# A change to a kernel

A Trainium2 kernel in Tile. Each change is traced through the code before it is run; then its result is given, and at the end why.

## The inputs

From the reference program:

~~~python
D_MODEL = 1024
BATCH = 1
SEQ = 256
DEPTH = 2
CHUNK = 64
HEAD_DIM = 64
EPS = 1e-6
ATTN_HEADS = 8
ATTN_WIDTH = ATTN_HEADS * HEAD_DIM
LEFT_CHUNKS = 8
BAND_CHUNKS = LEFT_CHUNKS + 1
BAND_LEN = BAND_CHUNKS * CHUNK
MAX_REL = 128
REL_TABLE = MAX_REL + CHUNK
SSM_WIDTH = D_MODEL // 4
SSM_GROUP = 16
SSM_GROUPS = SSM_WIDTH // SSM_GROUP
SSM_STATE = 64
DT_MIN = 1e-3
DT_MAX = 1e-1
RET_HEADS = 4
RET_WIDTH = RET_HEADS * HEAD_DIM
ROPE_BASE = 10000.0
MIX_WIDTH = ATTN_WIDTH + SSM_WIDTH + RET_WIDTH
IN_WIDTH = 3 * ATTN_WIDTH + SSM_WIDTH + 4 * RET_WIDTH
N_GROUPS = 4
EXPERTS_PER_GROUP = 8
N_EXPERTS = N_GROUPS * EXPERTS_PER_GROUP
TOP_K = 2
EXPERT_FF = 256
kernel_name = "hybrid_streaming_encoder_hmoe"
~~~

The reference program's inputs, by name, type and shape:

~~~text
x: float32 [1, 256, 1024]
c: float32 [1, 1024]
norm1_g: float32 [2, 1024]
norm2_g: float32 [2, 1024]
w_ada: float32 [2, 1024, 6144]
b_ada: float32 [2, 6144]
w_in: float32 [2, 1024, 2816]
attn_rel_bias: float32 [2, 8, 192]
ssm_a_re: float32 [2, 16, 64]
ssm_a_im: float32 [2, 16, 64]
ssm_log_dt: float32 [2, 16]
ssm_b_re: float32 [2, 16, 64, 16]
ssm_b_im: float32 [2, 16, 64, 16]
ssm_c_re: float32 [2, 16, 16, 64]
ssm_c_im: float32 [2, 16, 16, 64]
ssm_d: float32 [2, 256]
ssm_w_glu: float32 [2, 256, 256]
ssm_b_glu: float32 [2, 256]
ret_gn_g: float32 [2, 256]
w_out: float32 [2, 1024, 1024]
moe_w_group: float32 [2, 1024, 4]
moe_b_group: float32 [2, 4]
moe_w_expert: float32 [2, 1024, 32]
moe_b_expert: float32 [2, 32]
moe_w_gate: float32 [2, 32, 1024, 256]
moe_w_up: float32 [2, 32, 1024, 256]
moe_w_down: float32 [2, 32, 256, 1024]
final_g: float32 [1024]
~~~

## The kernel

This version passes the check below. Parts that the changes do not touch are left out, as marked.

~~~python
import collections
import contextlib
import numpy as np
import concourse.bacc as bacc
import concourse.bass as bass
import concourse.tile as tile
from concourse import mybir
from concourse.bass_utils import run_bass_kernel_spmd
F32 = mybir.dt.float32
F32R = mybir.dt.float32r
BF16 = mybir.dt.bfloat16
I32 = mybir.dt.int32
# ... lines 13 to 15 left out
L = 2
# ... lines 17 to 39 left out
def body(tc, I, O):
    nc = tc.nc
    V, G, A, PE, SP = nc.vector, nc.gpsimd, nc.scalar, nc.tensor, nc.sync
    with tc.tile_pool(name="cp", bufs=1) as cp, tc.tile_pool(name="ring", bufs=NW) as ring, \
            tc.tile_pool(name="pp", bufs=2, space=bass.MemoryType.PSUM) as pp:
# ... lines 45 to 60 left out
        def sb(shape, tag, dt=F32):
            name, a, b = now
            return (a if tag in FIRST[name] else b).tile(shape, dt, name=nm(tag), tag=tag, bufs=BUFS[name].get(tag, 1))
        def tagged(tag):
            return lambda shape, dt=F32: sb(shape, tag, dt)
        b4, b2, y2, b1_ = (tagged(t) for t in ("b4", "b2", "y2", "b1"))
# ... lines 67 to 70 left out
        def ps(tag):
            return pp.tile([128, 512], F32, name=nm(tag), tag=tag, bufs=2)
# ... lines 73 to 82 left out
        def load_wout(l, j):
            t = ring.tile([128, 2048], F32, name=nm("w"), tag="w")
            SP.dma_start(t.rearrange("p (k n) -> p k n", k=2),
                         I["w_out"][l, j * 256:(j + 1) * 256].rearrange("(k p) n -> p k n", p=128))
            return t
        turn = [0]
        def wslot():
            i = turn[0] % (NW + NW2 + NW3)
            turn[0] += 1
# ... lines 92 to 96 left out
        def load_gu(l, e, h):
            t = wslot()
            src = I["wgu"][l, e, h] if isinstance(e, int) else I["wgu"][l, bass.ds(e, 1), h].rearrange("o p n -> (o p) n")
            SP.dma_start(t, src)
            return t.rearrange("p (k n) -> p k n", k=4)
        def load_wd(l, e):
            t = wslot().rearrange("p (f n) -> p f n", f=2)
            src = I["moe_w_down"][l, e] if isinstance(e, int) else \
                I["moe_w_down"][l, bass.ds(e, 1)].rearrange("o r n -> (o r) n")
            SP.dma_start(t, src.rearrange("(f p) n -> p f n", p=128))
            return t.rearrange("p f (h n) -> p f h n", h=2)
        def part_gu(l, e, k):
            t = y2([128, 512])
            o = k % 4 * 512
            A.dma_start(t, I["wgu"][l, e, k // 4][:, o:o + 512])
            return t
        def part_wd(l, e, f, h):
            t = y2([128, 512])
            A.dma_start(t, I["moe_w_down"][l, e, f * 128:(f + 1) * 128, h * 512:(h + 1) * 512])
            return t
        cst = cp.tile([128, NCST], F32, name="cst")
        A.dma_start(cst, I["cst"])
        ada0 = [load_ada(0, 0, k) for k in range(8)]
        x = cp.tile([128, 2, 1024], F32, name="x")
        A.dma_start(x, I["x"].rearrange("o (t p) d -> p (o t) d", p=128))
        par, prb = {}, {}
        def load_par(l, eng):
            par[l] = sb([128, NPAR], "par")
            eng.dma_start(par[l], I["par"][l])
        def load_prb(l, eng):
            prb[l] = cp.tile([128, NPRB], F32, name=f"prb{l}", tag="prb")
            eng.dma_start(prb[l], I["prb"][l])
# ... lines 129 to 131 left out
        def Pm(l, n):
            if n in PRB:
                return prb[l][:, PRB[n][0]:PRB[n][1]]
            if n in PAR:
                return par[l][:, PAR[n][0]:PAR[n][1]]
            w = (CST[n][1] - CST[n][0]) // L
            return cst[:, CST[n][0] + l * w:CST[n][0] + (l + 1) * w]
        ident = C("ident")
        mhalf = cp.tile([128, 4], F32, name="mhalf")
        G.memset(mhalf, -0.5)
        ones_bf = cp.tile([128, 128], BF16, name="ones_bf")
        G.memset(ones_bf, 1.0)
# ... lines 144 to 146 left out
        A.activation(th, C("c"), AF.Tanh, scale=0.5)
        c1 = cp.tile([128, 8], F32, name="cc1")
        V.scalar_tensor_tensor(c1, th, 1.0, C("c"), op0=ALU.add, op1=ALU.mult)
        V.tensor_scalar(c1, c1, 0.5, None, op0=ALU.mult)
# ... lines 151 to 155 left out
        def ada(l, g, wt):
            acc = ps("ac")
# ... lines 158 to 161 left out
        def ada_slot(l, j):
            g, k = 1 + j // 8, j % 8
            if k == 0:
                ada_acc[l, g] = ps("ac")
            acc = ada_acc[l, g]
            w = ahead.pop((l, "ada", j), None) or load_ada(l, g, k)
# ... lines 168 to 170 left out
        def ada_row(acc):
            row = y2([128, 512])
            A.activation(row, acc, AF.Copy)
            return row
        def ada_finish(l, g, row):
            tp = ps("tr")
            for f in range(4):
                PE.transpose(tp[:, f * 128:(f + 1) * 128], row[:, f * 128:(f + 1) * 128], ident)
            V.tensor_tensor(modT[l][:, g * 16:(g + 1) * 16].rearrange("p (t f) -> p t f", t=4),
                            tp.rearrange("p (f t r) -> p t f r", f=4, t=4)[:, :, :, 0],
                            Pm(l, "bada")[:, g * 16:(g + 1) * 16].rearrange("p (t f) -> p t f", t=4), op=ALU.add)
        def mod(l, i):
            return modT[l][:, i * 8:(i + 1) * 8]
        def gate_row(l, i, dst, h):
            along(mod(l, i), dst, h)
        def along(v, dst, h):
            p = ps("tr")
# ... lines 188 to 190 left out
            A.activation(dst[:, h * 512:(h + 1) * 512], p, AF.Copy)
        def rsqrt(v, w, tag):
            y = sb([128, w], tag + "y")
            G.tensor_tensor(y, v, mhalf[:, :w], op=ALU.pow)
# ... lines 195 to 212 left out
        def rms(dst):
            r = rms_scale(dst[:, 0, 0:512])
            V.tensor_scalar(dst[:, 0], x[:, 0], r[:, 0:1], None, op0=ALU.mult)
            A.activation(dst[:, 1], x[:, 1], AF.Copy, scale=r[:, 1:2])
        def round_(dst, src, scale):
            MAGIC = 12582912.0
            V.tensor_scalar(dst, src, scale, MAGIC, op0=ALU.mult, op1=ALU.add)
            V.tensor_scalar(dst, dst, -MAGIC, None, op0=ALU.add)
# ... lines 221 to 253 left out
        def mod2pi(dst, src, n):
            round_(n, src, 1.0 / TWO_PI)
            V.scalar_tensor_tensor(dst, n, -C1, src, op0=ALU.mult, op1=ALU.add)
            V.scalar_tensor_tensor(dst, n, -C2, dst, op0=ALU.mult, op1=ALU.add)
            V.scalar_tensor_tensor(dst, n, -C3, dst, op0=ALU.mult, op1=ALU.add)
            V.tensor_scalar(dst, dst, PI, -PI, op0=ALU.min, op1=ALU.max)
        def sincos(sn, cs, ang, half, neg=False):
            A.activation(sn, ang, AF.Sin, scale=(-1.0 if neg else 1.0))
            A.activation(half, ang, AF.Sin, scale=0.5)
# ... lines 263 to 271 left out
        def s5_prep():
            ldt = C("ldt")
            _, dt = expm1(ldt, 16, "e1")
            live = sb([128, 16], "live")
# ... lines 276 to 278 left out
            V.tensor_tensor(zr, C("are"), dt, op=ALU.mult)
# ... lines 280 to 297 left out
            V.tensor_tensor(m2, C("are"), C("are"), op=ALU.mult)
# ... lines 299 to 302 left out
            V.tensor_tensor(t, nr, C("are"), op=ALU.mult)
# ... lines 304 to 306 left out
            V.tensor_tensor(t, ni, C("are"), op=ALU.mult)
            V.tensor_tensor(t2, nr, C("aim"), op=ALU.mult)
            V.tensor_tensor(t, t, t2, op=ALU.subtract)
# ... lines 310 to 316 left out
            for src, tc_, ts_ in ((ph, fine_c, fine_s), (ph16, crs_c, crs_s)):
                ang = b1_([128, 16, 16])
                red = b1_([128, 16, 16])
                nn = b1_([128, 16, 16])
# ... lines 321 to 323 left out
        def s5_layer_prep(l):
            bt = []
            bre = Pm(l, "bre").rearrange("p (t c) -> p t c", t=8)
            bim = Pm(l, "bim").rearrange("p (t c) -> p t c", t=8)
            cr = co_re[:, l * 8:(l + 1) * 8].unsqueeze(2).to_broadcast([128, 8, 32])
            ci = co_im[:, l * 8:(l + 1) * 8].unsqueeze(2).to_broadcast([128, 8, 32])
            for q in range(2):
                b1 = b1_([128, 8, 32])
                b2 = b1_([128, 8, 32])
                V.tensor_tensor(b1, bre, (cr, ci)[q], op=ALU.mult)
                V.tensor_tensor(b2, bim, (ci, cr)[q], op=ALU.mult)
                V.tensor_tensor(b1, b1, b2, op=(ALU.subtract, ALU.add)[q])
                z = sb([128, 2, 128], "bT")
                p = ps("tr")
                b1f = b1.rearrange("p t c -> p (t c)")
                for h in range(2):
                    PE.transpose(p[:, h * 128:(h + 1) * 128], b1f[:, h * 128:(h + 1) * 128], ident)
                A.activation(z.rearrange("p h s -> p (h s)"), p[:, 0:256], AF.Copy)
                bt.append(z)
            ncim = b1_([128, 256])
# ... lines 344 to 350 stand in the diff
                q = l * 8 + st
                E = E_[st] = b2([128, 2, 256])
                t1 = b1_([128, 16, 16])
                t2 = b1_([128, 16, 16])
                fc = fine_c[:, q, None, :].to_broadcast([128, 16, 16])
                fs = fine_s[:, q, None, :].to_broadcast([128, 16, 16])
                gc = crs_c[:, q, :].unsqueeze(2).to_broadcast([128, 16, 16])
# ... lines 358 to 360 left out
                G.tensor_tensor(t1, gc, fc, op=ALU.mult)
                G.tensor_tensor(t2, gs, fs, op=ALU.mult)
                G.tensor_tensor(Ec, t1, t2, op=ALU.subtract)
                G.tensor_tensor(t1, gc, fs, op=ALU.mult)
                G.tensor_tensor(t2, gs, fc, op=ALU.mult)
                G.tensor_tensor(Es, t1, t2, op=ALU.add)
            def inner(st0):
                bus = [ps("sc").rearrange("p (h s) -> p h s", h=2) for _ in range(2)]
                for c in range(2):
                    for i, bu in enumerate(bus):
                        o, h = 32 * ((st0 + i) % 4), st0 // 4
                        PE.matmul(bu[:, c], prep[0][c][o:o + 32, h, :], uT[o:o + 32, h, :], start=True, stop=True,
                                  tile_position=(o, 0))
                for i, bu in enumerate(bus):
                    scan(st0 + i, bu)
            def scan(st, bu):
                q = l * 8 + st
                E = E_.pop(st)
# ... lines 379 to 382 left out
                V.tensor_tensor(m1[:, 0], m1[:, 0], m2[:, 1], op=ALU.subtract)
# ... lines 384 to 392 left out
                z_[st] = z1, z2
            def outer(h):
                if h == 0:
                    end["y"] = ps("ac").rearrange("p (h s) -> p h s", h=2)
                for i in range(4):
                    for j in range(4):
                        st = 4 * h + j
                        z1, z2 = z_[st]
                        w = (Pm(l, "cre"), Pm(l, "cre"), prep[1], Pm(l, "cim"))[i][:, st * 32:st * 32 + 32]
# ... lines 402 to 406 left out
            def finish():
                v = b2([128, 2, 256])
                for h in range(2):
                    V.scalar_tensor_tensor(v[:, h], uT[:, h], Pm(l, "dskip")[:, h:h + 1], end["y"][:, h],
# ... lines 411 to 415 left out
                A.activation(t, t, AF.Tanh, scale=0.7978845608028654)
# ... lines 417 to 421 left out
            def glu():
                v, t, tf, vf = end["v"]
                zp = ps("sc").rearrange("p (h s) -> p h s", h=2)
                wg = Pm(l, "wglu").rearrange("p (k n) -> p k n", k=2)
                for f in range(2):
                    for k in range(2):
                        PE.matmul(zp[:, f], wg[:, k, f * 128:(f + 1) * 128], v[:, k], start=(k == 0), stop=(k == 1))
                for f in range(2):
                    A.activation(t[:, f], zp[:, f], AF.Tanh, bias=prep[2][:, f:f + 1])
                V.scalar_tensor_tensor(tf, tf, 1.0, vf, op0=ALU.add, op1=ALU.mult)
                A.activation(yT[0][:, 4:6, :], t, AF.Copy)
                G.tensor_tensor(yT[1][:, 4:6, :], t, yT[0][:, 4:6, :].bitcast(F32), op=ALU.subtract)
            return tables, inner, outer, finish, glu
        def attention(l, qT, kT, v, bias, yT):
            s_, p_ = {}, {}
            def scores(hp):
                scs = [ps("sc") for _ in range(2)]
                for a, b, q0, k1 in ((0, 256, 128, 256), (256, 384, 0, 128)):
                    for j, sc in enumerate(scs):
                        o = slice(64 * j, 64 * j + 64)
                        PE.matmul(sc[:, a:b], qT[o, hp, q0:q0 + 128], kT[o, hp, 0:k1], start=True, stop=True,
                                  tile_position=(64 * j, 0))
                for j, sc in enumerate(scs):
                    softmax(2 * hp + j, sc)
            def softmax(h, sc):
                s = s_[h] = y2([128, 512])
                mx = sb([128, 2], "mx")
                sm = sb([128, 2], "smx")
                V.tensor_tensor_reduce(s[:, 0:256], sc[:, 0:256], bias[h // 4][:, h % 4, :], -1.0, 3e38,
                                       op0=ALU.add, op1=ALU.min, accum_out=mx[:, 0:1])
                V.tensor_tensor_reduce(s[:, 256:384], sc[:, 256:384], bias[h // 4][:, h % 4, 128:256], -1.0, 3e38,
                                       op0=ALU.add, op1=ALU.min, accum_out=mx[:, 1:2])
                A.activation(s[:, 0:256], s[:, 0:256], AF.Exp, bias=mx[:, 0:1], scale=-1.0, accum_out=sm[:, 0:1])
                A.activation(s[:, 256:384], s[:, 256:384], AF.Exp, bias=mx[:, 1:2], scale=-1.0, accum_out=sm[:, 1:2])
                V.reciprocal(sm, sm)
                A.activation(s[:, 0:256], s[:, 0:256], AF.Copy, scale=sm[:, 0:1])
                A.activation(s[:, 256:384], s[:, 256:384], AF.Copy, scale=sm[:, 1:2])
            def turn(h):
                s = s_.pop(h)
                tp = ps("tr")
                PE.transpose(tp[:, 0:128], s[:, 256:384], ident)
                PE.transpose(tp[:, 128:256], s[:, 0:128], ident)
                PE.transpose(tp[:, 256:384], s[:, 128:256], ident)
# ... lines 465 to 471 stand in the diff
                        o, hc = 64 * j, slice((2 * hp + j) * 64, (2 * hp + j) * 64 + 64)
                        q, k = ((slice(0, 256), slice(0, 256)), (slice(128, 256), slice(256, 384)))[t]
                        PE.matmul(op[o:o + 64, q], v[:, t, hc], pT[j][:, k], start=(t == 0), stop=(t == 1),
                                  tile_position=(0, o), skip_group_check=True)
# ... lines 476 to 482 stand in the diff
            def start():
                T_["q"], T_["k"] = (y2([128, 2, 256]) for _ in range(2))
                T_["s"] = [y2([128, 512])[:, 0:384] for _ in range(4)]
            def rope(t):
                a = T_["a", t] = y2([128, 16, 32])
                b = y2([128, 8, 2, 32])
                qv = qkr[:, t].rearrange("p (h f) -> p h f", f=32)
                qv2 = qkr[:, t].rearrange("p (h j f) -> p h j f", j=2, f=32)
# ... lines 491 to 495 left out
                V.tensor_tensor(av[:, :, 0, :], av[:, :, 0, :], b[:, :, 0, :], op=ALU.subtract)
                V.tensor_tensor(av[:, :, 1, :], av[:, :, 1, :], b[:, :, 1, :], op=ALU.add)
            def turn(t):
                af = T_.pop(("a", t)).rearrange("p h f -> p (h f)")
                tp = ps("tr")
                for c in range(4):
                    PE.transpose(tp[:, c * 128:(c + 1) * 128], af[:, c * 128:(c + 1) * 128], ident)
                tk = slice(t * 128, (t + 1) * 128)
                for i, n in enumerate("qk"):
                    A.activation(T_[n][:, :, tk], tp[:, i * 256:(i + 1) * 256].rearrange("p (c s) -> p c s", c=2), AF.Copy)
            def scores(c):
                scs = [ps("sc") for _ in range(2)]
                kTr, qTr = T_["k"], T_["q"]
                for a, b, k0, q0 in ((0, 256, 0, 0), (256, 384, 128, 128)):
                    for j, sc in enumerate(scs):
                        o = slice(64 * j, 64 * j + 64)
                        PE.matmul(sc[:, a:b], kTr[o, c, k0:k0 + 128], qTr[o, c, q0:256], start=True, stop=True,
                                  tile_position=(64 * j, 0))
                for j, sc in enumerate(scs):
# ... lines 515 to 518 left out
                    A.activation(s[:, 128:256], sc[:, 128:256], AF.Copy)
            def mix(t):
                sT = T_["s"]
                yp = ps("tr")
                for h in range(4):
                    ye, vc = yp[:, h * 64:(h + 1) * 64], slice(h * 64, (h + 1) * 64)
                    PE.matmul(ye, sT[h][:, t * 128:(t + 1) * 128], vgr[:, 0, vc], start=True, stop=(t == 0))
                    if t:
                        PE.matmul(ye, sT[h][:, 256:384], vgr[:, 1, vc], start=False, stop=True)
                y = b1_([128, 4, 64])
                A.activation(y.rearrange("p h e -> p (h e)"), yp[:, 0:256], AF.Copy)
# ... lines 530 to 532 left out
                V.tensor_tensor(y, y, mu.unsqueeze(2).to_broadcast([128, 4, 64]), op=ALU.subtract)
                sq = b1_([128, 4, 64])
# ... lines 535 to 539 left out
                V.tensor_tensor(y, y, r.unsqueeze(2).to_broadcast([128, 4, 64]), op=ALU.mult)
                tg = T_["g", t] = b1_([128, 256])
                gr = vgr[:, t, 256:512]
                A.activation(tg, gr, AF.Tanh, scale=0.5)
                V.scalar_tensor_tensor(tg, tg, 1.0, gr, op0=ALU.add, op1=ALU.mult)
                V.tensor_tensor(tg, tg, y.rearrange("p h e -> p (h e)"), op=ALU.mult)
            def out(t):
                tg = T_.pop(("g", t))
# ... lines 548 to 561 stand in the diff
        def split_w(w):
            par_[0] += 1
            with tc.high_priority(offset=PRIO):
                wh = sb([128, 2, 512], "wh", F32R)
                A.activation(wh[:, 0], w, AF.Copy)
                lo_eng[par_[0] % len(lo_eng)].tensor_tensor(wh[:, 1], w, wh[:, 0].bitcast(F32), op=ALU.subtract)
            return wh
        THREE = ((0, 0), (0, 1), (1, 0))
        def product(a, get_w, ks, turned, evac, step, banks=None, last=True):
            pt = banks or [ps("mm") for _ in range(2)]
            n = len(ks)
            whs = {}
            def half(i, t):
                k = ks[i]
                first, end = banks is None and i == 0, last and i == n - 1
                if turned:
                    for f in range(2):
                        fs = slice((2 * t + f) * 128, (2 * t + f + 1) * 128)
                        for m, (x_, w_) in enumerate(THREE):
                            PE.matmul(pt[t][:, f * 256:(f + 1) * 256], whs[i][:, w_, fs], a[x_][:, k],
                                      start=first and f + m == 0, stop=end and m == 2, skip_group_check=True)
                else:
                    ts_ = slice(t * 128, (t + 1) * 128)
                    for m, (x_, w_) in enumerate(THREE):
                        PE.matmul(pt[t], a[x_][:, k, ts_], whs[i][:, w_], start=first and m == 0, stop=end and m == 2)
            def done(t):
                with tc.high_priority(offset=PRIO):
                    evac(t, pt[t])
            for i in range(n):
                whs[i] = split_w(get_w(ks[i]))
                half(i, 0)
                if not last or i < n - 3:
                    half(i, 1)
                elif i == n - 1:
                    done(0)
                    for j in range(n - 3, n):
                        half(j, 1)
# ... lines 599 to 605 stand in the diff
            def run(g):
                for f, args in todo.pop(g, ()):
                    f(*args)
            with tc.manual_schedule(engines={mybir.EngineType.PE}):
                lo_eng[:] = [V]
                early_ada = sum((l, "ada", j) in ahead for j in range(16))
                for j in range(early_ada):
                    ada_slot(l, j)
                wu = load_win(l, 0).rearrange("p (k n) -> p k n", k=8)
                load_par(l, SP)
                uT = sb([128, 2, 256], "uT")
                yT = [big(F32R).rearrange("p (c s) -> p c s", c=8) for _ in range(2)]
                prep = []
                tables, inner, outer, finish, glu = s5(l, prep, uT, yT)
                for st in range(2):
                    tables(st)
                whu = [split_w(wu[:, k:k + 2].rearrange("p k n -> p (k n)")) for k in range(0, 8, 2)]
                if l:
                    rms(xn)
                h2 = [early(F32R).rearrange("p (c s) -> p c s", c=8) for _ in range(2)]
                sh, a = mod(l, 0), sb([128, 8], "acol")
                V.scalar_tensor_tensor(a, mod(l, 1), 1.0, Pm(l, "g1n"), op0=ALU.add, op1=ALU.mult)
                for c in range(0, 8, 2):
                    p = ps("tr").rearrange("p (c s) -> p c s", c=2)
                    for j in range(2):
                        for t in range(2):
                            PE.transpose(p[:, j, t * 128:(t + 1) * 128], xn[:, t, (c + j) * 128:(c + j + 1) * 128], ident)
                    h = y2([128, 2, 256])
                    for j in range(2):
                        s_, a_ = sh[:, c + j:c + j + 1], a[:, c + j:c + j + 1]
                        if c % 4:
                            A.activation(h[:, j], p[:, j], AF.Identity, bias=s_, scale=a_)
                        else:
                            V.tensor_scalar(h[:, j], p[:, j], a_, s_, op0=ALU.mult, op1=ALU.add)
                    A.activation(h2[0][:, c:c + 2], h, AF.Copy)
                    V.tensor_tensor(h2[1][:, c:c + 2], h, h2[0][:, c:c + 2].bitcast(F32), op=ALU.subtract)
                pu = ps("mm")
                for k2 in range(4):
                    for k in (0, 1):
                        for f in range(2):
                            fs = slice(k * 256 + f * 128, k * 256 + (f + 1) * 128)
                            for m, (x_, w_) in enumerate(THREE):
                                PE.matmul(pu[:, f * 256:(f + 1) * 256], whu[k2][:, w_, fs], h2[x_][:, 2 * k2 + k],
                                          start=k2 + k + m + f == 0, stop=k2 + k + m == 6, skip_group_check=True)
                A.activation(uT.rearrange("p f s -> p (f s)"), pu, AF.Copy)
                prep.extend(pre())
                win = {}
                def get_win(b):
                    def get(k):
                        i = 1 + 2 * b + k // 4
                        if k % 4 == 0:
# ... lines 657 to 742 stand in the diff
                        tmp = y2([128, 512])
                        V.tensor_tensor(tmp, p, gr1[:, hs], op=ALU.mult)
# ... lines 745 to 757 stand in the diff
            wr = Pm(l, "wr").rearrange("p (k n) -> p k n", k=8)
            sh2 = mod(l, 3)
            a2 = a2s[l] = cp.tile([128, 8], F32, name=nm("a2"), tag="a2")
            V.scalar_tensor_tensor(a2, mod(l, 4), 1.0, Pm(l, "g2n"), op0=ALU.add, op1=ALU.mult)
            p = ps("tr")
            for k in range(8):
                PE.matmul(p[0:40, 0:1], wr[:, k, :], sh2[:, k:k + 1], start=(k == 0), stop=(k == 7))
            lc = cp.tile([40, 1], F32, name=nm("lc"), tag="lc")
            A.activation(lc, p[0:40, 0:1], AF.Copy)
            V.tensor_tensor(wr, wr, a2.unsqueeze(2).to_broadcast([128, 8, 40]), op=ALU.mult)
            rbs[l] = lc
        def route_bias(l):
            p = ps("tr")
            PE.matmul(p[:, 0:40], rbs[l].to_broadcast([40, 128]), ident[0:40, 0:40], start=True, stop=True)
            V.tensor_tensor(Pm(l, "rb"), Pm(l, "rb"), p[:, 0:40], op=ALU.add)
        def route(l, filler, scaled):
            wr = Pm(l, "wr").rearrange("p (k n) -> p k n", k=8)
            xT = {}
            pl = ps("sc")
            def turned(h, t):
                xT[h, t] = b2([128, 512])
                p = ps("tr")
# ... lines 780 to 786 left out
            ss = squares.pop()
            scr = y2([128, 512])
            row_squares(ss, 1, 0, scr)
            for h, t in ((0, 0), (0, 1), (1, 0)):
                p = turned(h, t)
                A.activation(xT[h, t], p, AF.Copy)
            logits(0, 0)
            p = turned(1, 1)
# ... lines 795 to 805 left out
            for t in range(2):
                V.scalar_tensor_tensor(lg[:, t], pl[:, t * 40:(t + 1) * 40], r[:, t:t + 1], Pm(l, "rb"),
# ... lines 808 to 828 left out
            V.scalar_tensor_tensor(flat(ev2), flat(oh1), -1e30, flat(ev), op0=ALU.mult, op1=ALU.add)
# ... lines 830 to 839 left out
            pq = ps("tr")
# ... lines 841 to 848 left out
            def weights():
# ... lines 850 to 852 left out
                V.tensor_tensor(ge, lg[:, :, 32:36], m5[:, :, 4:5].to_broadcast([128, 2, 4]), op=ALU.subtract)
                e = sb([128, 2, 5], "ee")
                V.tensor_tensor(e.rearrange("p t g -> p (t g)"), m2, m1, op=ALU.subtract)
# ... lines 856 to 871 left out
            def order():
                pc = ps("ac")
# ... lines 874 to 879 left out
                V.scalar_tensor_tensor(key, cnt[:, FIX:NE], 64.0, own, op0=ALU.mult, op1=ALU.subtract)
# ... lines 881 to 887 left out
                def sorted_(dst, src):
                    V.tensor_tensor(tmp, oh, src[:, None, :].to_broadcast(sq), op=ALU.mult)
                    V.tensor_reduce(dst, tmp, axis=AX.X, op=ALU.add)
# ... lines 891 to 908 left out
        def matrix(D_, at, pos, w):
            n = pos.shape[2]
            for t in range(2):
                V.tensor_tensor(D_[:, t, at:at + n * w].rearrange("p (e s) -> p e s", s=w),
                                C("iota")[:, None, 0:w].to_broadcast([128, n, w]),
                                pos[:, t].unsqueeze(2).to_broadcast([128, n, w]), op=ALU.is_equal)
        def experts(posm, comb, xhi, xlo, a2, sh2, gr2, l, ahead=True, D0=None, between=None, order=None):
            hg, Dm = {}, {}
            rounds = []
            if ahead:
                numi, posd, comd = order
                _, num = nc.values_load_multi_w_load_instructions(
                    numi[0:1, :], engines=(mybir.EngineType.SP,), min_val=FIX, max_val=NE - 1,
                    skip_runtime_bounds_check_because="sums of a permutation's 0/1 rows times FIX..NE-1")
                i = 0
                while i < NE:
# ... lines 925 to 927 left out
                    j = slice(i - FIX, i - FIX + n) if i >= FIX else slice(i, i + n)
# ... lines 929 to 931 left out
            else:
                for r in range(16):
                    j = slice(2 * r, 2 * r + 2)
                    rounds.append((r // 4, r % 4 * 128, CAP, posm[:, :, j], comb[:, :, j], [2 * r, 2 * r + 1]))
            last = {r[0]: i for i, r in enumerate(rounds)}
            def gather(blk):
                Dm[blk] = b4([128, 2, 512], F32R)
                for b, po, w, pos, _, _ in rounds:
                    if b == blk:
                        matrix(Dm[blk], po, pos, w)
                gathered(blk, slice(0, rounds[last[blk]][1] + 128), 1)
            def gathered(blk, ss, n):
                pc = {}
                w = ss.stop - ss.start
                for c0 in range(0, 8, n):
                    for i in range(0, 4, 2):
                        for c in range(c0, c0 + n):
                            if i == 0:
                                pc[c] = ps(("tr", "ac")[c // 2 % 2])[:, 0:w]
                            cs = slice(c * 128, (c + 1) * 128)
# ... lines 952 to 954 left out
                    for c in range(c0, c0 + n):
                        if (blk, c) not in hg:
                            hg[blk, c] = b2([128, 512])
                        h = hg[blk, c][:, ss]
                        if c % 2 or n > 1 and c in (0, 2):
                            A.activation(h, pc[c], AF.Identity, bias=sh2[:, c:c + 1], scale=a2[:, c:c + 1])
                        else:
                            V.tensor_scalar(h, pc[c], a2[:, c:c + 1], sh2[:, c:c + 1], op0=ALU.mult, op1=ALU.add)
            def slots(r):
                blk, po, w, _, cmb, es = rounds[r]
                Dc = b1_([128, 2, 128])
                for t in range(2):
                    G.tensor_tensor(Dc[:, t].rearrange("p (e s) -> p e s", s=w),
                                    Dm[blk][:, t, po:po + 128].bitcast(F32).rearrange("p (e s) -> p e s", s=w),
                                    cmb[:, t].unsqueeze(2).to_broadcast([128, len(es), w]), op=ALU.mult)
                tp = ps("tr")
                for t in range(2):
                    PE.transpose(tp[:, t * 128:(t + 1) * 128], Dc[:, t], ident)
                cw = sb([128, 1], "cw")
                V.tensor_reduce(cw, tp[:, 0:256], axis=AX.X, op=ALU.add)
                sT = b1_([128, 256], F32R)
                V.tensor_scalar(sT, tp[:, 0:256], 0.0, None, op0=ALU.is_gt)
                return cw, sT
            def gate_up(r, cw):
                blk, po, w, _, _, es = rounds[r]
                gu = ps("mm")
                if ahead:
                    ws = [[load_gu(l, e, h) for e in es] for h in range(2)]
                for k, j in [(k, j) for k in range(8) for j in range(len(es))] if ahead else \
                        [(k, j) for j in range(len(es)) for k in range(8)]:
                    o = w * j
                    PE.matmul(gu[o:o + w, :], hg[blk, k][:, po + o:po + o + w],
                              ws[k // 4][j][:, k % 4] if ahead else part_gu(l, es[j], k),
                              start=(k == 0), stop=(k == 7), tile_position=(0, o))
                si = b1_([128, 256])
                A.activation(si, gu[:, 0:256], AF.Silu)
                act = b1_([128, 256])
                V.scalar_tensor_tensor(act, gu[:, 256:512], cw, si, op0=ALU.mult, op1=ALU.mult)
                return act
            def turned(act):
                tq = ps("mm")
                for f in range(2):
                    PE.transpose(tq[:, f * 128:(f + 1) * 128], act[:, f * 128:(f + 1) * 128], ident)
                aT = b1_([128, 256])
                A.activation(aT, tq[:, 0:256], AF.Copy)
                return aT
            def down(r, aT):
                _, _, w, _, _, es = rounds[r]
                yp = [ps("sc") for _ in range(2)]
# ... lines 1004 to 1012 left out
            def outputs(yp, end=False):
                out = []
                for h in range(2):
# ... lines 1016 to 1021 left out
                    A.activation(yh, y, AF.Copy)
                    yl = y2([128, 512], F32R)
                    V.tensor_tensor(yl, y, yh.bitcast(F32), op=ALU.subtract)
                    out.append((yh, yl))
                return out
            def scatter(sT, ys):
                for h, (yh, yl) in enumerate(ys):
                    hs = slice(h * 512, (h + 1) * 512)
                    for t in range(2):
                        p = ps(("ac", "tr")[h])
# ... lines 1032 to 1038 left out
            if not ahead:
                for r in range(16):
# ... lines 1041 to 1043 left out
                    scatter(sT, outputs(down(r, turned(gate_up(r, cw)))))
                return
            sTs, ys, aT = {}, {}, {}
            def downs(r, end=False):
                ys[r] = outputs(down(r, aT.pop(r)), end)
            def scatters(n):
                for r in sorted(ys)[:len(ys) - n]:
                    scatter(sTs.pop(r), ys.pop(r))
            def run(rs):
                with tc.manual_schedule(engines={mybir.EngineType.PE}):
                    for r in rs:
                        blk, po, _, _, _, es = rounds[r]
                        if r == 0:
                            Dm[0] = D0
                            gathered(0, slice(0, 256), 4)
# ... lines 1059 to 1064 left out
                        if r == 0:
                            gathered(0, slice(256, rounds[last[0]][1] + 128), 1)
                        if len(es) == 2:
# ... lines 1068 to 1070 left out
                            aT[r] = turned(act)
                        else:
# ... lines 1073 to 1075 left out
                            aT[r] = turned(act)
# ... lines 1077 to 1084 left out
        def moe(l, more):
            gr2 = sb([128, 1024], "gr2")
            turn[0] = 0
            nxt = [(k, load_ada(l + 1, 0, k, wslot())) for k in range(8)] if more else []
            acc = ps("ac") if more else None
            rows = [(l, 5, gr2, h) for h in range(2)]
            def filler(n):
                if rows and n > 1:
                    for a in rows:
                        gate_row(*a)
# ... lines 1095 to 1103 left out
            def scaled(r):
                for t in range(2):
                    for h in range(2):
                        hs = slice(h * 512, (h + 1) * 512)
                        if t and h:
                            G.tensor_scalar(xhi[:, t, hs], x[:, t, hs], r[:, t:t + 1], None, op0=ALU.mult)
                        else:
                            A.activation(xhi[:, t, hs], x[:, t, hs], AF.Copy, scale=r[:, t:t + 1])
            with tc.manual_schedule(engines={mybir.EngineType.PE, mybir.EngineType.DVE}):
# ... lines 1113 to 1115 left out
                for h in range(2):
                    hs = slice(h * 512, (h + 1) * 512)
                    for t in range(2):
                        V.scalar_tensor_tensor(xlo[:, t, hs], x[:, t, hs], r[:, t:t + 1], xhi[:, t, hs].bitcast(F32),
                                               op0=ALU.mult, op1=ALU.subtract)
# ... lines 1121 to 1133 left out
                fetch(l + 1)
        def fetch(n):
            for j in range(5):
                ahead[n, "ada", j] = load_ada(n, 1, j)
            ahead[n, 0] = load_win(n, 0)
        with phase("prep"):
            s5_prep()
        for l in range(L):
# ... lines 1142 to 1152 stand in the diff
                load_prb(l + 1, SP)
        with phase("fin"):
            fg = b4([128, 1024])
            for h in range(2):
                along(cst[:, CST["fg"][0]:CST["fg"][1]], fg, h)
            o = big().rearrange("p (t d) -> p t d", t=2)
            r = rms_scale(o[:, 0, 0:512])
            for h in range(2):
                hs = slice(h * 512, (h + 1) * 512)
                for t in range(2):
                    V.scalar_tensor_tensor(o[:, t, hs], x[:, t, hs], r[:, t:t + 1], fg[:, hs], op0=ALU.mult, op1=ALU.mult)
                    SP.dma_start(O["out"].rearrange("o (t p) d -> p (o t) d", p=128)[:, t, hs], o[:, t, hs])
# ... lines 1165 to 1182 left out
def prepare(inp):
# ... lines 1184 to 1202 left out
    prb = np.zeros((L, 128, NPRB), f)
    for l in range(L):
        wr = np.concatenate([inp["moe_w_expert"][l], inp["moe_w_group"][l], np.zeros((D, 4), f)], axis=1)
        rb = np.concatenate([inp["moe_b_expert"][l], inp["moe_b_group"][l], np.full(4, -1e30, f)])
        v = {"bglu": col(inp["ssm_b_glu"][l], 2), "dskip": col(inp["ssm_d"][l], 2), "gng": col(inp["ret_gn_g"][l], 2),
# ... lines 1208 to 1216 left out
        for n, (a, b) in PAR.items():
            par[l][:, a:b] = v[n]
        for n, (a, b) in PRB.items():
            prb[l][:, a:b] = v[n]
    w = inp["w_in"]
    win = np.empty((L, 11, 128, 2048), f)
    def cols(l, a, b):
# ... lines 1224 to 1230 stand in the diff
    rb = inp["attn_rel_bias"]
    q = np.arange(128)[:, None]
    k = np.arange(128)[None, :]
    off = np.clip(k - 128 - q, -128, 63) + 128
    dia = np.clip(k - q, -128, 63) + 128
    bias = np.stack([rb[:, :, off], rb[:, :, dia]], axis=2)
    bias = np.ascontiguousarray(bias.transpose(0, 3, 1, 2, 4)).reshape(L, 128, 2048)
# ... lines 1238 to 1240 left out
    return {"x": inp["x"], "cst": cst, "par": par, "prb": prb, "w_ada": inp["w_ada"], "win": win, "bias": bias,
            "w_out": inp["w_out"], "wgu": wgu.reshape(L, NE, 2, 128, 2048), "moe_w_down": inp["moe_w_down"]}
def kernel(**inputs):
    arrays = prepare(inputs)
    nc = bacc.Bacc("TRN2", target_bir_lowering=False, num_devices=1, dynamic_dma_scratch_size=1024)
    I = {}
    feed = {}
    for n, a in arrays.items():
        a = np.ascontiguousarray(a)
        feed[f"in_{n}_dram"] = a
        I[n] = nc.dram_tensor(f"in_{n}_dram", a.shape, mybir.dt.from_np(a.dtype), kind="ExternalInput").ap()
    O = {"out": nc.dram_tensor("out_0_dram", (1, S, D), F32, kind="ExternalOutput").ap()}
    with tile.TileContext(nc) as tc:
        body(tc, I, O)
    r = run_bass_kernel_spmd(nc, [feed], core_ids=[0])
    return r.results[0]["out_0_dram"]
~~~

## The check

Each version is built for the chip and then run in the instruction-level simulator with its race detector on. The run must end, and the outputs must be finite and agree with the reference within bounds. A version can fail by a data race, a semaphore race, a deadlock, NaN or inf, wrong values, a read of memory that it has not written, or a refusal by the build. The simulator fills memory that was never written with NaN and refuses most reads of bytes that still belong to an earlier tile. Tile gives a tile its slot at its first write; tiles of one tag take their slots in the order in which the code first writes them, while other ready work may be reordered; a deadlock over slots is found when the kernel is built. The race detector takes semaphore waits and drains, with what follows from them, as order. Queue order serves between TensorE's matmuls and transposes, except in the row-tile case below; on another engine it does not order a compute instruction's write after an earlier compute instruction's read, whatever the distance. It also counts as data races, when nothing orders them, two engines on one PSUM bank and 32-partition quadrant, reads included; two matmuls from different row tiles of one tiling mode into one bank and quadrant; and two Pool instructions in which different Q7 cores both read or both write the same 16 partitions, the cores being counted from each operand's start partition. A wait on an engine's compute instruction covers its earlier compute instructions. Most reads of SBUF or PSUM bytes last written under another tensor's name are refused, padding included.

## Change 1, to the kernel above

~~~diff
--- before.py
+++ after.py
@@ -344,7 +344,9 @@
             V.tensor_scalar(ncim, Pm(l, "cim"), -1.0, None, op0=ALU.mult)
             hb = sb([128, 2], "hb")
             V.tensor_scalar(hb, Pm(l, "bglu"), 0.5, None, op0=ALU.mult)
-            return bt, ncim, hb
+            hg = sb([128, 2], "hgn")
+            V.tensor_scalar(hg, Pm(l, "gng"), 0.5, None, op0=ALU.mult)
+            return bt, ncim, hb, hg
         def s5(l, prep, uT, yT):
             E_, z_, end = {}, {}, {}
             def tables(st):
@@ -465,7 +467,7 @@
                 pT = p_[h] = y2([128, 512])
                 A.activation(pT[:, 0:384], tp[:, 0:384], AF.Copy)
             def mix(hp):
-                op = ps("ac")
+                op = ps("tr")
                 pT = [p_.pop(2 * hp + j) for j in range(2)]
                 for t in range(2):
                     for j in range(2):
@@ -476,7 +478,7 @@
                 A.activation(yT[0][:, hp, :], op[:, 0:256], AF.Copy)
                 V.tensor_tensor(yT[1][:, hp, :], op[:, 0:256], yT[0][:, hp, :].bitcast(F32), op=ALU.subtract)
             return scores, turn, mix
-        def retention(l, qkr, vgr, yT):
+        def retention(l, prep, qkr, vgr, yT):
             cos = C("cos").rearrange("p (t f) -> p t f", t=2)
             sin = C("sin").rearrange("p (t f) -> p t f", t=2)
             T_ = {}
@@ -548,14 +550,12 @@
                 tp = ps("tr")
                 for c in range(2):
                     PE.transpose(tp[:, c * 128:(c + 1) * 128], tg[:, c * 128:(c + 1) * 128], ident)
-                gng = Pm(l, "gng")
-                yr = b1_([128, 2, 128])
+                tk = slice(t * 128, (t + 1) * 128)
                 for c in range(2):
-                    V.tensor_scalar(yr[:, c], tp[:, c * 128:(c + 1) * 128],
-                                    gng[:, c:c + 1], 0.5, op0=ALU.mult, op1=ALU.mult)
-                tk = slice(t * 128, (t + 1) * 128)
-                A.activation(yT[0][:, 6:8, tk], yr, AF.Copy)
-                V.tensor_tensor(yT[1][:, 6:8, tk], yr, yT[0][:, 6:8, tk].bitcast(F32), op=ALU.subtract)
+                    yc, gn = tp[:, c * 128:(c + 1) * 128], prep[3][:, c:c + 1]
+                    A.activation(yT[0][:, 6 + c, tk], yc, AF.Copy, scale=gn)
+                    V.scalar_tensor_tensor(yT[1][:, 6 + c, tk], yc, gn, yT[0][:, 6 + c, tk].bitcast(F32),
+                                           op0=ALU.mult, op1=ALU.subtract)
             return start, rope, turn, scores, mix, out
         par_ = [0]
         lo_eng = [V, G]
@@ -599,7 +599,7 @@
                     done(1)
                 step(i)
             return pt
-        def mixing(l, pre, xn, r4):
+        def mixing(l, pre, xn):
             todo = collections.defaultdict(list)
             def at(g, f, *args):
                 todo[g].append((f, args))
@@ -657,86 +657,81 @@
                             win[i] = load_win(l, i).rearrange("p (k n) -> p k n", k=4)
                         return win[i][:, k % 4, :]
                     return get
-                for st in range(0, 8, 2):
+                for st, g, before in ((0, 1, None), (2, 8, 1), (4, 16, 8), (6, 28, 20)):
                     for i in range(2 if st else 0):
-                        at(4 * st - 4 + i, tables, st + i)
-                    at(2 + 4 * st, inner, st)
-                for h in range(2):
-                    at(18 + 15 * h, outer, h)
-                at(35, finish)
-                at(39, glu)
+                        at(before, tables, st + i)
+                    at(g, inner, st)
+                at(22, outer, 0)
+                at(37, outer, 1)
+                at(37, finish)
                 for j in range(early_ada, 16):
                     g = 2 + int((j - early_ada) * 36 / (16 - early_ada))
                     at(g, ada_slot, l, j)
                     if j % 8 == 7:
                         at(g + 1, lambda i: ada_finish(l, i, ada_acc[l, i]), 1 + j // 8)
-                qkr, vgr = r4
-                start, rope, rturn, rscores, rmix, rout = retention(l, qkr, vgr, yT)
-                at(7, start)
-                at(8, rope, 0)
-                at(8, rope, 1)
-                at(11, rturn, 0)
-                at(12, rturn, 1)
-                for c in range(2):
-                    at(14 + c, rscores, c)
-                at(17, rmix, 0)
-                at(18, rmix, 1)
-                at(28, rout, 0)
-                at(29, rout, 1)
                 qT = b4([128, 4, 256])
                 kT = b4([128, 4, 256])
                 v = b4([128, 2, 512])
-                att = {}
-                def attend():
-                    bias = [sb([128, 1024], "r4").rearrange("p (h k) -> p h k", h=4) for _ in range(2)]
-                    for i, b in enumerate(bias):
-                        SP.dma_start(b, I["bias"][l, :, i * 1024:(i + 1) * 1024].rearrange("p (h k) -> p h k", h=4))
-                        G.memset(b.rearrange("p h (j k) -> p h j k", j=2)[0:64, :, 1, 64:128], -1e30)
-                    att["s"], att["t"], att["m"] = attention(l, qT, kT, v, bias, yT)
-                at(31, attend)
+                bias = [sb([128, 1024], "r4").rearrange("p (h k) -> p h k", h=4) for _ in range(2)]
+                for i, b in enumerate(bias):
+                    SP.dma_start(b, I["bias"][l, :, i * 1024:(i + 1) * 1024].rearrange("p (h k) -> p h k", h=4))
+                    G.memset(b.rearrange("p h (j k) -> p h j k", j=2)[0:64, :, 1, 64:128], -1e30)
+                scores, turn, mix = attention(l, qT, kT, v, bias, yT)
+                for hp, (g0, g1, g2) in enumerate(((18, 20, 25), (20, 23, 26), (23, 26, 29), (26, 29, 32))):
+                    at(g0, scores, hp)
+                    for j in range(2):
+                        at(g1 + j, turn, 2 * hp + j)
+                    at(g2, mix, hp)
+                ret = {}
+                def retain():
+                    ret["in"] = [sb([128, 2, 512], "r4") for _ in range(2)]
+                    ret["steps"] = retention(l, prep, *ret["in"], yT)
+                    ret["steps"][0]()
+                at(30, retain)
+                def later(g, i, *args):
+                    at(g, lambda: ret["steps"][i](*args))
+                for t in range(2):
+                    later(32, 1, t)
+                    later(34 + t, 2, t)
                 for c in range(2):
-                    at(34 + 2 * c, lambda c: att["s"](c), c)
-                for h in range(2):
-                    at(38 + h, lambda h: att["t"](h), h)
-                def to_token(dst):
-                    return lambda t, p: A.activation(dst[:, t], p, AF.Copy)
+                    later(37 + c, 3, c)
+                def to_v(t, p):
+                    A.activation(v[:, t], p, AF.Copy)
+                def to_vgr(t, p):
+                    A.activation(ret["in"][1][:, t], p, AF.Copy)
                 def to_qkr(t, p):
                     d = C("decay")[:, t * 8:(t + 1) * 8].unsqueeze(2).to_broadcast([128, 8, 64])
-                    V.tensor_tensor(qkr[:, t].rearrange("p (h f) -> p h f", h=8),
+                    V.tensor_tensor(ret["in"][0][:, t].rearrange("p (h f) -> p h f", h=8),
                                     p.rearrange("p (h f) -> p h f", h=8), d, op=ALU.mult)
                 def to_q(t, p):
                     A.activation(qT[:, 2 * t:2 * t + 2, :], p.rearrange("p (f s) -> p f s", f=2), AF.Copy, scale=0.125)
                 def to_k(t, p):
                     A.activation(kT[:, 2 * t:2 * t + 2, :], p.rearrange("p (f s) -> p f s", f=2), AF.Copy)
-                for b, (turned, evac) in enumerate(((False, to_qkr), (False, to_token(vgr)), (True, to_q), (True, to_k),
-                                                    (False, to_token(v)))):
+                for b, (turned, evac) in enumerate(((True, to_q), (True, to_k), (False, to_v), (False, to_qkr),
+                                                    (False, to_vgr))):
                     product(h2, get_win(b), range(8), turned, evac, lambda i: run(8 * b + i))
                 for g in sorted(todo):
                     run(g)
                 lo_eng[:] = [V]
-                wo = [load_wout(l, j).rearrange("p (k n) -> p k n", k=2) for j in (2, 3, 0, 1)]
-                wo = wo[2:] + wo[:2]
+                wo = [load_wout(l, j).rearrange("p (k n) -> p k n", k=2) for j in range(4)]
                 gr1 = b4([128, 1024])
                 bank = []
+                _, _, _, _, rmix, rout = ret["steps"]
                 def out_w(h):
                     return lambda k: wo[k // 2][:, k % 2, h * 512:(h + 1) * 512]
                 def out_chunk(k):
                     bank[:] = product(yT, out_w(0), [k], False, None, lambda i: None, banks=list(bank) or None, last=False)
-                fill = [(out_chunk, (k,)) for k in (6, 7, 4, 5)]
-                fill += [(gate_row, (l, 2, gr1, h)) for h in range(2)]
-                def next_fill():
-                    if fill:
-                        f, args = fill.pop(0)
-                        f(*args)
-                for hp in range(4):
-                    if hp < 2:
-                        att["s"](hp + 2)
-                    for h in (2 * hp + 2, 2 * hp + 3):
-                        if h < 8:
-                            att["t"](h)
-                        if hp:
-                            next_fill()
-                    att["m"](hp)
+                rmix(0)
+                rmix(1)
+                out_chunk(0)
+                gate_row(l, 2, gr1, 0)
+                out_chunk(1)
+                gate_row(l, 2, gr1, 1)
+                glu()
+                out_chunk(2)
+                rout(0)
+                out_chunk(3)
+                rout(1)
                 def to_x(h):
                     hs = slice(h * 512, (h + 1) * 512)
                     def evac(t, p):
@@ -745,13 +740,13 @@
                         V.tensor_tensor(x[:, t, hs], x[:, t, hs], tmp, op=ALU.add)
                     return evac
                 route_prep(l)
-                product(yT, out_w(0), range(4), False, to_x(0), lambda i: None, banks=bank)
+                product(yT, out_w(0), range(4, 8), False, to_x(0), lambda i: None, banks=bank)
                 ss = cp.tile([128, 2, 2], F32, name=nm("ss"), tag="ss")
                 squares.append(ss)
                 scr = y2([128, 512])
                 for t in range(2):
                     row_squares(ss, 0, t, scr)
-                product(yT, out_w(1), (4, 5, 6, 7, 0, 1, 2, 3), False, to_x(1), lambda i: route_bias(l) if i == 1 else None)
+                product(yT, out_w(1), range(8), False, to_x(1), lambda i: route_bias(l) if i == 1 else None)
         a2s, rbs = {}, {}
         squares = []
         def route_prep(l):
@@ -1142,11 +1137,10 @@
             more = l + 1 < L
             with phase("mix"):
                 xn = early().rearrange("p (t d) -> p t d", t=2)
-                r4 = [sb([128, 2, 512], "r4") for _ in range(2)]
                 if l == 0:
                     rms(xn)
                     ada(l, 0, ada0)
-                mixing(l, lambda: s5_layer_prep(l), xn, r4)
+                mixing(l, lambda: s5_layer_prep(l), xn)
             with phase("moe"):
                 moe(l, more)
             if more:
@@ -1224,7 +1218,7 @@
         return w[l][:, a:b].reshape(8, 128, b - a).transpose(1, 0, 2)
     for l in range(L):
         win[l, 0] = cols(l, 1536, 1792).reshape(128, 2048)
-        for j, a in enumerate((1792, 2304, 0, 512, 1024)):
+        for j, a in enumerate((0, 512, 1024, 1792, 2304)):
             c = cols(l, a, a + 512)
             for i in range(2):
                 win[l, 1 + 2 * j + i] = c[:, 4 * i:4 * i + 4].reshape(128, 2048)
~~~

### Trace

1. The diff, hunk by hunk.
 - `s5_layer_prep`: a new [128, 2] tile, tag `hgn`, holds 0.5 * `gng`; the returned tuple grows from three to four.
 - Attention `mix`: the PSUM tile `op` moves from tag `ac` to tag `tr` (two banks each).
 - `retention` takes `prep`; its `out` drops the `b1_` tile `yr` and writes `yT` chunks 6 and 7 straight from PSUM `tp`.
 - `mixing` loses `r4`. Hook steps change, attention runs inside the products, and retention comes last. `bias` takes tag `r4` first, then `ret["in"]`. `wo` and the output chunks go in natural order.
 - The loop over layers stops making `r4`.
 - `prepare` reorders the column blocks to 0, 512, 1024, 1792, 2304.

2. The weight order. Does product b read the right columns? `get_win(b)` loads indices 1+2b and 2+2b, and `win[l, 1 + 2 * j + i]` stores block j there. The products run `to_q`, `to_k`, `to_v`, `to_qkr`, `to_vgr`; the blocks start at 0, 512, 1024 (q, k, v), then 1792 and 2304, the two blocks that previously fed `to_qkr` and `to_token(vgr)` in that order. Index 0, used by `fetch`, is untouched. The order matches.

3. The step clock. `run(8 * b + i)` gives steps 0 to 39. Inside `product`, at i = 7, `done(0)` and `done(1)` are called before `step(i)`. So q is evacuated before hook 7, k before 15, v before 23, qkr before 31 and vgr before 39.
 - `scores(0)` at 18 reads qT and kT: both written.
 - `mix(0)` at 25 reads v: written.
 - `retain` at 30 makes `ret["in"]`; `to_qkr` uses it at i = 7 of b = 3, after hook 30. The dictionary key exists.
 - `rope` at 32 reads qkr, written before hook 31.
 - `rmix(0)` and `rmix(1)` come after step 39, so vgr is written.
 No hook key exceeds 39, and `later` indexes 1, 2, 3 as rope, turn, scores of `return start, rope, turn, scores, mix, out`.

4. Order within a shared hook, by registration.
 - Hook 20: `turn(0)` (registered by hp 0), then `scores(1)`. Hook 23: `turn(2)`, then `scores(2)`. Hook 26: `mix(1)`, `turn(4)`, `scores(3)`.
 - `mix(1)` at 26 needs heads 2 and 3, turned at 23 and 24. `mix(2)` at 29 needs heads 4 and 5, turned at 26 and 27. `mix(3)` at 32 needs heads 6 and 7, turned at 29 and 30. Each `p_.pop` finds its key.
 - Hook 1: `inner(0)`, then `tables(2)` and `tables(3)`; tables 0 and 1 come before the products. Hook 8: `inner(2)`, then tables 4 and 5, used at 16. Tables 6 and 7 at 20 serve `inner(6)` at 28.
 - `outer(0)` at 22 needs `z_` 0 to 3, made by 8. `outer(1)` at 37 needs 4 to 7, made by 28; `finish` is registered after it at 37.

5. Tag `r4`. Its buffer count is in lines left out. Even with two: bias tiles are written first, and their last reader is `softmax` in `scores(3)` at 26. qkr and vgr are first written at `to_qkr` and `to_vgr`, later in code. Does freeing the bias need anything written after qkr? No, the softmax needs only q, k and bias. In layer 1 the bias DMA waits at most for readers of layer 0's tiles, all earlier. The memset on `[0:64, :, 1, 64:128]` overlaps the DMA that Tile tracks and follows it. No cycle.

6. PSUM `ac`. Layer 0 with `early_ada` = 0: group 1 holds a bank from hook 2 to j = 7 at 17; group 2 starts at j = 8, hook 20, and ends at j = 15, hook 35; `end["y"]` takes the other bank from 22 to 37. At 20 the banks hold group 2 and a free one; at 22 both are full. An attention `mix` in `ac` at 25 would have to wait behind both; it now uses `tr`. With `early_ada` = 5, group 1 ends at 8, group 2 spans 11 to 34, and y again 22 to 37. Two banks suffice.

7. PSUM `tr`. Can `mix` meet a held bank? Every `tr` tile printed is filled by a run of TensorE work and then read by A or V without needing later TensorE work. In `mix` the matmuls have `tile_position=(0, o)`, one row tile; start with t = 0 covers 0:256 in quadrants 0-1 (j = 0) and 2-3 (j = 1), and t = 1 adds to 128:256. Start clears bits per bank and quadrant, as the Trainium skill's PSUM page says, so j = 1 does not erase j = 0. Changing bank alters nothing there.

8. Tag `y2`. The count is left out; does the order close a cycle? Writes go s0 s1, p0, s2 s3, p1, p2, s4 s5, p3. At most p0 p1 p2 s3 s4 s5 are live, six. Even with five, s5 waits for s3, which the `turn(3)` transposes free; p3 would then wait for `mix(0)`, whose TensorE work does not wait for the p3 copy. After `mix(3)` frees p6 and p7, rope writes a0 b0 a1 b1, then q and k at 34, a row at 35, and four score tiles at 37 and 38: the same six, q k and four s, as the old retention held. `start()` at 30 only calls `tile()`, so it claims no slot until first writes.

9. Tag `b1`. Previously `ncim`, the two held `tg` tiles and the temporaries of tables overlapped. Now rmix comes after `outer(1)`, where ncim has its last use, and `yr` is gone. If `z` and E share a tag, E6 may wait on Pool at 20 until `outer(0)` at 22 frees z; `outer(0)` needs no E6, so the wait ends. Lines 384 to 392, which would show the tag, are left out.

10. The new `out`. `prep[3][:, c:c + 1]` is [128, 1] of `hgn`. Who writes it? `V.tensor_scalar(hg, Pm(l, "gng"), 0.5, ...)` in `pre()`, before the products; `load_par(l, SP)` precedes it and any `prb` load is earlier still. The activation with a pointer scale and Copy is a form `rms` uses. The `scalar_tensor_tensor` has one PSUM tensor input, `yc`, the other in SBUF, so VectorE's limit of one PSUM input holds. Value: tp * (0.5 * gng) minus its rounded part, the old hi/lo split.

11. Bank sharing in that loop: ScalarE for c = 1 and VectorE for c = 0 both read `tp`'s bank. Is that a collision? The PSUM page counts reads against reads. Both accesses are to one tile, and Tile orders any two engines' accesses to one bank within a tensor. The c = 0 pair is also tied through `yT[0]`. It closes.

12. The tail. `out_chunk(0)` opens the `mm` banks with `first` true; chunks 1 to 3 pass `banks`; `range(4, 8)` finishes with `last` true. Chunks 0 to 3 read attention rows, all mixed by 32. `glu` writes chunks 4:6 and the two `rout` calls 6 and 7, before the product that reads them. The second half uses `range(8)`, all written. `wo` holds four ring tiles as before. `gate_row(l, 2, ...)` needs group 1, finished at 18 or earlier. `gr1` is still the fourth `b4` tile, after qT, kT and v.

13. `hgn` adds one small tile with the default count of one; the space total cannot be formed.

14. Weighing: no step left a fault. The riskiest new access is `to_qkr` into `r4` slots that held the bias; it closes because `scores(3)` at 26 is the bias's last reader and `retain` at 30 precedes the write. The residual doubt lies in the unprinted buffer counts, where a slot cycle would show at build. The forecast is that the version passes.

Verdict before the run: it passes the check (chance of passing: 85 in 100).

### Result

The version passed the check. It also gave the right result on a Trainium2 chip.

## Why change 1 passed

A near version deadlocked:

~~~text
DeadlockException: Deadlock detected!
Tile ac_230_1184 (needed by I-1185, InstMatmult from kernel.py::476) is waiting for a slot of tag 'ac' of pool 'pp' (bufs=2); all of that tag's slots are held by ac_193_1021, ac_209_1078.
Tile wh_273_1344 (needed by I-1345, InstActivation from kernel.py::566) is waiting for a slot of tag 'wh' of pool 'mix_47' (bufs=5); all of that tag's slots are held by wh_231_1191, wh_244_1245, wh_248_1262, wh_257_1299, wh_262_1324.
[cut]
~~~

From that version to this one:

~~~diff
--- before.py
+++ after.py
@@ -468,5 +468,5 @@
                 A.activation(pT[:, 0:384], tp[:, 0:384], AF.Copy)
             def mix(hp):
-                op = ps("ac")
+                op = ps("tr")
                 pT = [p_.pop(2 * hp + j) for j in range(2)]
                 for t in range(2):
~~~

The change runs attention inside the products, and `at(g2, mix, hp)` puts the four mixes at hooks 25, 26, 29 and 32. Tag `ac` has two banks. With `early_ada` 0, ada group 2 holds one from hook 20 to 35; with 5, from 11 to 34. `at(22, outer, 0)` opens `end["y"]` in the other, read by `finish` only at 37. No `ac` slot is free at 25.

`op = ps("tr")` keeps the mixes off that tag. Each printed `tr` tile is filled, copied out and released without needing later TensorE work.

The near version differs only in `op = ps("ac")`. Its message shows `ac_230_1184`, needed by an `InstMatmult`, waiting while `ac_193_1021` and `ac_209_1078` hold both slots; these are likely group 2 and `end["y"]`. The matmuls that finish them come later in TensorE's order, apparently fixed by `tc.manual_schedule`. The `wh` line likely follows: five split weights wait for product matmuls behind the stuck mix.

The earlier passing kernel also had `op = ps("ac")`, protected because `att["m"](hp)` ran after all hooks, with both accumulators read out.

The deciding rule, that a slot cycle is a deadlock at build, comes from the check and the message; the lifetimes come from the code.

The trace in hindsight. Step 6 decided it: it recounted both `ac` lifetimes and said a mix in `ac` at 25 "would have to wait behind both", which is the near version's deadlock. Step 7 closed the other half, that `tr` is not held across later TensorE work.



The pass settles the doubts over slot counts: `y2` in step 8, `r4` in step 5, and `b1` and the `E` and `z` tags in step 9. It also settles the space for `hgn` in step 13. Steps 5, 8 and 9 rested on buffer counts or lines left out, and the shared tag in step 9 was a guess. Step 14 named the `r4` writes as the riskiest access; the near run shows the choice of `ac` or `tr` was the tighter point.

To carry over. When work that takes a PSUM tile is moved into a stretch where TensorE follows the code's order, list which accumulators of that tag stay open across the new place, and check that a slot is free without needing TensorE work that comes later.
